# A change to a kernel

A Trainium2 kernel in Tile. Each change is traced through the code before it is run; then its result is given, and at the end why.

## The inputs

From the reference program:

~~~python
D_MODEL = 1024
BATCH = 1
SEQ = 256
DEPTH = 2
CTX_LEN = 256
GRID_W = 64
EPS = 1e-6
N_MOD = 9
D_FF = 2816
FNET_GROUPS = 4
FNET_GROUP_DIM = 128
FNET_DIM = FNET_GROUPS * FNET_GROUP_DIM
NA_HEADS = 8
NA_HEAD_DIM = 64
NA_DIM = NA_HEADS * NA_HEAD_DIM
NA_KH = 8
NA_KW = 16
AB_IN_DIM = FNET_DIM + 3 * NA_DIM
AB_OUT_DIM = FNET_DIM + NA_DIM
MLA_HEADS = 8
MLA_NOPE = 128
MLA_ROPE = 64
MLA_V = 128
MLA_Q_RANK = 384
MLA_KV_RANK = 128
MLA_IN_DIM = MLA_Q_RANK + MLA_KV_RANK + MLA_ROPE
ROPE_BASE = 10000.0
Q_BLOCK = 128
N_EVEN = (DEPTH + 1) // 2
N_ODD = DEPTH // 2
DEPTH_2 = 1
ATTN_GROUPS = ((128, 1), (512, 4), (2048, 16))
N_ATTN_GROUPS = 3
HEADS_PER_GROUP = 8
HEAD_DIM_A = 64
ATTN_GROUP_WIDTH = HEADS_PER_GROUP * HEAD_DIM_A
ATTN_QKV_WIDTH = N_ATTN_GROUPS * ATTN_GROUP_WIDTH
DN_HEADS = 8
DN_HEAD_DIM = 128
DN_WIDTH = DN_HEADS * DN_HEAD_DIM
CONV_WIDTH = 4
CHUNK = 64
N_EXPERT_GROUPS = 4
EXPERTS_PER_GROUP = 4
N_EXPERTS = N_EXPERT_GROUPS * EXPERTS_PER_GROUP
def setup_inputs(seed=0):
    out = dict(first_inputs(seed))
    for name, value in second_inputs(seed + 1).items():
        if name != "x":
            out[name + "_2"] = value
    return out
def setup_inputs(seed=0):
    import zlib
    import numpy as np
    out = dict(_drawn_inputs(seed))
    spreads = {}
    factors = {'norm_g': 3.672,
     'ab_rpb': 8.0,
     'mla_g_q': 8.0,
     'mla_g_kv': 8.0,
     'q_norm_2': 5.176,
     'k_norm_2': 8.0,
     'dn_out_norm_2': 2.88,
     'b_router_group_2': 5.364,
     'b_router_expert_2': 8.0,
     'norm_ple_2': 18.278}
    for name, (base, spread) in spreads.items():
        noise = np.random.default_rng([zlib.crc32(name.encode()), seed]).standard_normal(out[name].shape)
        drawn = base * np.exp(spread * noise) if base else spread * noise
        out[name] = __import__('jax').numpy.asarray(drawn.astype(out[name].dtype))
    for name, factor in factors.items():
        out[name] = (out[name] * factor).astype(out[name].dtype)
    return out
~~~

## The kernel

This version passes the check below. Parts that the changes do not touch are left out, as marked.

~~~python
import math
from contextlib import ExitStack
import numpy as np
import concourse.bass as bass
import concourse.tile as tile
from concourse import mybir
from concourse._compat import with_exitstack
F32 = mybir.dt.float32
F32R = mybir.dt.float32r
AF = mybir.ActivationFunctionType
ALU = mybir.AluOpType
AX = mybir.AxisListType
PSUM = bass.MemoryType.PSUM
D = 1024
KD = 8
S = 256
EPS = 1e-6
# ... lines 18 to 30 left out
    off, arrays, at = {}, [], 0
# ... lines 32 to 37 left out
def _constants():
# ... lines 39 to 42 left out
    base = _pack(dict(ident=np.eye(128), ones=np.ones((128, 128)), sel=sel))
# ... lines 44 to 69 left out
    triu = (i[:, None] <= i[None]).astype(np.float32)
    late = np.where(i[:, None] <= i[None], 0, NEG)
    levels = []
    for lv in range(7):
        b = 1 << lv
        levels.append((i[:, None] // (2 * b) == i[None] // (2 * b)) & ((i[:, None] // b) % 2 == 0) & ((i[None] // b) % 2 == 1))
    pick1, pick2 = np.zeros((2, 128, 96))
# ... lines 77 to 83 stand in the diff
CONST = _constants()
def _cols(a):
    return np.asarray(a, np.float32).reshape(-1, 128).T
def _rows(a):
    return np.broadcast_to(np.asarray(a, np.float32).reshape(1, -1), (128, np.size(a)))
def layout(i):
    conv = np.asarray(i["conv_w_2"])[0].reshape(4, 24, 128).transpose(2, 1, 0).reshape(128, 96)
# ... lines 91 to 106 left out
    out = {"vecs": vecs, "bias": b, "xt": xt, "pt": np.asarray(i["p_2"])[0, 0].T,
# ... lines 108 to 130 left out
class Stream:
    RAW = 3
    PARTS = 6
    HALF = 1024
# ... lines 135 to 149 left out
    def _source(self, i, e=0):
        name, idx, k0, kn, c0, cn = self.order[i][:6]
        src = self.tensors[name]
        for j in idx:
            src = src[j]
        if self.order[i][-1] == "pair":
            src = src[k0 + e]
            k0 = 0
        return src[k0 * 128:(k0 + kn) * 128, :].rearrange("(k p) c -> p k c", p=128), kn, c0, cn
    def _load(self, i, e):
        rows, kn, c0, cn = self._source(i, e)
# ... lines 161 to 163 left out
        if kind is None or kind == "pair":
            nc.sync.dma_start(out=t[:, 0:kn * cn].rearrange("p (k c) -> p k c", k=kn), in_=rows[:, :, c0:c0 + cn])
        elif kind == "twice":
            v = t[:, 0:2 * kn * cn].rearrange("p (k r c) -> p k r c", k=kn, r=2)
            for r in range(2):
                nc.sync.dma_start(out=v[:, :, r, :], in_=rows[:, :, c0:c0 + cn])
        else:
            h0, hn, d0, dn = kind
            v = t[:, 0:kn * hn * dn].rearrange("p (k h d) -> p k h d", k=kn, h=hn)
            for k in range(kn):
                nc.sync.dma_start(out=v[:, k], in_=rows[:, k, :].rearrange("p (h d) -> p h d", d=192)[:, h0:h0 + hn, d0:d0 + dn])
# ... lines 175 to 187 left out
        per = max(1, self.HALF // cn)
        return cn, per, [(k, min(per, kn - k)) for k in range(0, kn, per)]
    def _split(self, i, u, eng):
        cn, per, units = self._units(i)
        k, n = units[u][0] * cn, units[u][1] * cn
        if eng is None and u in self.aside:
            eng = self.nc.gpsimd
        self.parts.setdefault(i, []).append(self.split(self.raw[i, 0][:, k:k + n], n, eng))
    def split(self, r, n, eng=None):
        hi, lo = [self.pool.tile([128, self.HALF], F32R, tag=t, bufs=self.PARTS, name=t) for t in ("hi", "lo")]
        self.nc.scalar.copy(hi[:, 0:n], r)
        (eng or self.nc.vector).tensor_tensor(out=lo[:, 0:n], in0=r, in1=hi[:, 0:n].bitcast(F32), op=ALU.subtract)
        return hi, lo
    def _whole(self, i, e):
        place = self.wide[i, e]
        if place != "r":
            rows, kn, c0, cn = self._source(i, e)
            n = {"h": 1, "p": 2, "s": 4, "x": 4}[place]
            t = []
            for h in range(n):
                if place == "p":
                    t.append(self.pool.tile([128, self.HALF], F32, tag=("hi", "lo")[h], bufs=self.PARTS, name="whole"))
# ... lines 210 to 213 left out
                self.nc.sync.dma_start(out=t[h].rearrange("p (k c) -> p k c", c=min(w, cn)),
                                       in_=rows[:, k:k + max(1, w // cn), c0 + c:c0 + c + min(w, cn)])
# ... lines 216 to 246 left out
    def take(self, *key, held=0):
# ... lines 248 to 261 left out
        cn, per, units = self._units(i)
        halves = self.parts.pop(i)
        assert len(halves) == len(units)
        def part(k, c, w=128):
            hi, lo = halves[k // per]
            o = (k % per) * cn + c
            return hi[:, o:o + w], lo[:, o:o + w]
# ... lines 269 to 273 left out
    def add(self, gen, after=None):
# ... lines 275 to 310 left out
class Build:
    def __init__(self, ctx, tc, t, out, orders, stop=None):
        self.ctx, self.tc, self.t, self.out, self.stop = ctx, tc, t, out, stop
        self.nc = nc = tc.nc
        self.V, self.A, self.G, self.P = nc.vector, nc.scalar, nc.gpsimd, nc.tensor
        self.keep = ctx.enter_context(tc.tile_pool(name="keep", bufs=1))
# ... lines 317 to 326 left out
    def t1(self, shape, tag, bufs=2, dt=F32):
        return self.tmp.tile(shape, dt, tag=tag, bufs=bufs, name=tag)
# ... lines 329 to 331 left out
        self.A.dma_start(out=c, in_=self.t["k_" + name])
# ... lines 333 to 340 left out
    def dot(self, o, lhsT, rhs, start=True, stop=True, **k):
        self.P.matmul(o, lhsT, rhs, start=start, stop=stop, **k)
    def tt(self, out, a, b, op, eng=None):
        (eng or self.V).tensor_tensor(out=out, in0=a, in1=b, op=op)
# ... lines 345 to 351 left out
        self.V.scalar_tensor_tensor(out=out, in0=a, scalar=s, in1=b, op0=op0, op1=op1)
# ... lines 353 to 357 left out
    def act(self, out, a, f, **k):
        self.A.activation(out=out, in_=a, func=f, **k)
    def split(self, hi, lo, src, bias=None):
# ... lines 361 to 379 left out
    def ada_first(self, pool, halves, raws):
# ... lines 381 to 391 left out
        def fetch():
            rows = pool.tile([128, 512], F32, tag="rows", bufs=1, name="rows")
# ... lines 394 to 418 left out
    def ada(self, pool, l, ms, streams, pace):
# ... lines 420 to 428 left out
        def fold(acc):
            f = pool.tile([128, 512], F32, tag="fold", bufs=1, name="fold")
            half = slice(0, 64), slice(64, 128)
# ... lines 432 to 436 left out
        def reduce(m, n, f):
# ... lines 438 to 441 left out
            if len(streams) == 2:
                red = self.mods[:, at, :, 4 * n:4 * n + 4].rearrange("p s k -> p k s")
                bias = self.vec("ada_b", at * 8 + 4 * n, 4).unsqueeze(2).to_broadcast([128, 4, 2])
            else:
                red = self.mods[:, at, streams[0], :].rearrange("p (n k) -> p k n", n=2)
                bias = self.vec("ada_b", at * 8, 8).rearrange("p (n k) -> p k n", n=2)
# ... lines 448 to 480 left out
    def squares(self, acc, k, src, scale=None, last=3):
# ... lines 482 to 496 left out
        self.V.reciprocal(out=r, in_=r)
# ... lines 498 to 542 left out
        def after(d, s=None):
# ... lines 544 to 555 left out
        n.after, n.start, n.first = after, start, first
# ... lines 557 to 562 left out
        n.both = lambda k: (n.h[0][:, k, :], n.h[1][:, k, :])
# ... lines 564 to 575 left out
    def add_to_x(self, o, d, s, gate):
        for i in BOTH if s is None else (s,):
            c = slice(i * 256, i * 256 + 256)
            src = o[:, c] if s is None else o
            self.stt(self.xs[i][:, d], src, gate[:, i, d:d + 1], self.xs[i][:, d], ALU.mult, ALU.add)
    def outputs(self, take, kn, act, gate, nxt, both, k_at=0):
# ... lines 582 to 615 left out
    def ffn(self, l, j, nm, streams, nxt):
        both = len(streams) == 2
# ... lines 618 to 628 left out
        with self.tc.tile_pool(name="ffn", bufs=1) as ap:
# ... lines 630 to 632 left out
            def act(g, u, h, lo, pair=False):
                sg = ap.tile([128, 512], F32, tag="sg", bufs=2, name="sg")
                self.act(sg, g, AF.Silu)
                self.mul(sg, sg, u)
                self.split(h, lo, sg.rearrange("p (b n) -> p b n", b=2) if pair else sg)
# ... lines 638 to 691 left out
    def softmax(self, s, p, scale=1.0):
        mx = self.t1([128, 1], "mx", 4)
        self.V.tensor_reduce(out=mx, in_=s, axis=AX.X, op=ALU.max, negate=True)
# ... lines 695 to 697 left out
        self.act(p, s, AF.Exp, bias=mx, scale=scale, accum_out=sm)
        rc = self.t1([128, 1], "rc", 4)
        self.V.reciprocal(out=rc, in_=sm)
# ... lines 701 to 730 left out
    def start(self, s):
# ... lines 732 to 739 left out
        self.A.dma_start(out=self.x, in_=xv[:, :, 0:256])
        self.ident, self.ones = self.kb("ident"), self.kb("ones")
        self.eps = self.keep.tile([128, 1], F32, name="eps")
# ... lines 743 to 756 left out
    def first_block(self):
        with self.tc.tile_pool(name="ada0", bufs=1) as pool:
# ... lines 759 to 804 left out
    def fourier_na(self, nm, nxt):
        with self.tc.tile_pool(name="mix", bufs=1) as mp:
# ... lines 807 to 852 left out
            def attend(hb, st):
                nk, k0 = (4, 0) if st == 0 else (2, 256)
                bias = {}
                def load_bias(h):
                    if st == 0:
                        bias[h] = mp.tile([128, 2, S], F32, tag="bias", bufs=2, name="bias")
# ... lines 859 to 868 left out
                def apply(h, pt):
# ... lines 870 to 873 left out
                    c = slice(st * 256, st * 256 + 256)
# ... lines 875 to 883 left out
            def fourier():
                for g in range(4):
                    for st in BOTH:
# ... lines 887 to 891 left out
                        self.A.copy(z, o.rearrange("p (b c) -> p b c", b=2))
# ... lines 893 to 899 left out
            def second(st, g, z):
# ... lines 901 to 905 left out
                c = slice(st * 256, st * 256 + 256)
# ... lines 907 to 927 left out
    def mla(self, nm, nxt):
        with self.tc.tile_pool(name="mla", bufs=1) as mp:
# ... lines 930 to 938 left out
            def rope(v):
# ... lines 940 to 942 left out
                a = self.t1([128, 256], "y", 3)
# ... lines 944 to 946 left out
            def norm_q():
                yield 0, 800
                r = yield from self.rstd(acc_q, 256, 384)
                for b in range(3):
                    self.stt(cq[:, b, :], cq[:, b, :], self.vec("g_q", b), r, ALU.mult, ALU.mult)
# ... lines 952 to 954 left out
            def norm_kv(s):
                c = slice(256 * s, 256 * s + 256)
                yield 0, 800
                r = yield from self.rstd(acc_k[:, c], 256, 128)
                self.stt(ckv[:, c], ckv[:, c], self.vec("g_kv"), r, ALU.mult, ALU.mult)
# ... lines 960 to 964 left out
            for b in range(2):
                self.A.copy(cq[:, b, :], o[b])
# ... lines 967 to 970 left out
            self.A.copy(cq[:, 2, :], o[0])
            self.squares(acc_q, 2, cq[:, 2, :])
            gq = self.side.add(norm_q())
            self.A.copy(ckv[:, 0:256], o[1])
# ... lines 975 to 979 left out
            self.A.copy(kr[:, 0:256], o[0])
            o = self.lanes(self.mm())
            self.main(self.project(w1, 1, 8, nm.get(1), 256, o, b_at=1))
            self.A.copy(ckv[:, 256:512], o[0])
# ... lines 984 to 987 left out
            self.A.copy(kr[:, 256:512], o[0])
# ... lines 989 to 996 left out
            for b in range(2):
                self.A.copy(qr[:, 2 * b:2 * b + 2, :], o[b].rearrange("p (b n) -> p b n", b=2))
# ... lines 999 to 1001 left out
            for i in range(2):
# ... lines 1003 to 1005 left out
                for b in range(2):
                    self.A.copy(qn[:, 4 * i + 2 * b:4 * i + 2 * b + 2, :], o[b].rearrange("p (b n) -> p b n", b=2))
# ... lines 1008 to 1011 left out
            for b in range(8):
                o = self.mm()
                self.dot3(o, w(0, b * 128), (kh, kl), True, True)
                (self.A.copy if b % 2 else self.V.tensor_copy)(kn[:, b, :], o)
                self.side.advance(640)
            w = self.W.take("mla_w_uv", (0,), 0, 1, 0, D)
            for c in range(2):
                for b in range(4):
                    o = self.mm()
                    ts = slice(b * 128, b * 128 + 128)
                    self.dot3(o, (kh[:, ts], kl[:, ts]), w(0, c * 512, 512), True, True)
                    (self.A.copy if b % 2 else self.V.tensor_copy)(vt[:, b, c * 512:c * 512 + 512], o)
# ... lines 1024 to 1026 left out
            scale = 192 ** -0.5
            def heads(hs, i, ps):
                def scores(h, qb, p):
                    r = slice(64 * (h % 2), 64 * (h % 2) + 64)
                    qs = slice(qb * 128, qb * 128 + 128)
# ... lines 1032 to 1034 left out
                    self.softmax(s, p, scale)
# ... lines 1036 to 1047 left out
            self.outputs(lambda d, held: self.W.take("mla_w_o", (0,), 0, 8, d * 128, 256, held=held), 8,
                         lambda k: (oh[:, k, :], ol[:, k, :]), lambda: self.mods[:, 14], nxt, False)
    def second_block(self):
        with self.tc.tile_pool(name="two", bufs=1) as tp:
            self.tp = tp
            self.k2 = self.load_const(tp, "two")
            self.w_route = tp.tile([128, KD, 20], F32, name="w_route")
# ... lines 1055 to 1062 stand in the diff
                return tuple(t[:, k, :] for t in self.h2t)
            self.h2 = h2
            tags = {"s": "s2", "x": "x4", "h": "h2l"}
            bufs = {"s": self.NS, "x": 4, "h": 1}
            self.W.spare = lambda n: tp.tile([128, 512 if n in "sx" else 2048], F32, tag=tags[n], bufs=bufs[n], name="whole")
            self.mixer2()
            if self.stopped("mix2"):
                return
# ... lines 1071 to 1076 left out
    def h2_tiles(self):
        self.h2t = [self.tp.tile([128, KD, 256], F32R, tag=n, bufs=1, name=n) for n in ("h2h", "h2l")]
    def last_squares(self, d):
        xd = self.x[:, d]
        self.squares(self.acc1[:, 0:256], d, xd, last=KD - 2)
        self.squares(self.acc2[:, 0:256], d, xd, scale=self.vec("final_g", d), last=KD - 2)
    def raw_h(self, gain, between=()):
        lo = [self.slotr("rl") for _ in range(4)]
        hi = [self.pair(F32R) for _ in range(4)]
        for k in range(KD):
            xk = self.x[:, k]
            h = hi[k // 2][:, k % 2, :]
            self.act(h, xk, AF.Identity, scale=gain(k))
            self.stt(lo[k // 2][:, k % 2, :], xk, gain(k), h.bitcast(F32), ALU.mult, ALU.subtract)
            for f in between[k:k + 1]:
                f()
        return lambda k: (hi[k // 2][:, k % 2, :], lo[k // 2][:, k % 2, :])
# ... lines 1094 to 1098 left out
    def fill_h(self, gain, r):
        hh, hl = self.h2t
        ys = {}
        for k in range(KD + 1):
            if k < KD:
                ys[k] = self.t1([128, 256], "y", 3)
                self.stt(ys[k], self.x[:, k], gain(k), r, ALU.mult, ALU.mult)
# ... lines 1106 to 1109 left out
    def double_norm(self, gg, box):
        self.h2n = 0
        eps2 = self.t1([128, 1], "eps2", 1)
        self.V.memset(eps2, EPS * EPS)
        yield 0, 1500
        self.stt(self.acc2[:, 0:256], self.acc1[:, 0:256], EPS, self.acc2[:, 0:256], ALU.mult, ALU.add)
# ... lines 1116 to 1120 left out
        r = self.t1([128, 512], "rstd")
        r2, r1 = r[:, 0:256], r[:, 256:512]
        self.act(r2, o[:, 0:256], AF.Sqrt, scale=1.0 / D, bias=eps2)
        self.V.reciprocal(out=r2, in_=r2)
        box.append(r2)
        self.act(r1, o[:, 256:512], AF.Sqrt, scale=1.0 / D, bias=self.eps)
# ... lines 1127 to 1129 left out
        self.V.reciprocal(out=r1, in_=r1)
        for k in range(KD):
            xk = self.x[:, k]
            self.stt(xk, xk, self.vec("final_g", k), r1, ALU.mult, ALU.mult)
            yield 0, 1200
    NS = 26
    def slot(self, name):
        return self.tp.tile([128, 512], F32, tag="s2", bufs=self.NS, name=name)
    def slot2(self, name):
        return self.slot(name).rearrange("p (b n) -> p b n", b=2)
    def pair(self, dt=F32):
        return self.tp.tile([128, 2, 256], dt, tag="xc", bufs=4, name="xc")
    def slotr(self, name):
        return self.tp.tile([128, 2, 256], F32R, tag="s2", bufs=self.NS, name=name)
    def pick(self, name, i):
        return self.k2(name)[:, 31 - i:95 - i]
    def columns(self, rows, n, factor=None):
        t = self.t1([128, 256], "y", 3)[0:n]
        if factor is None:
            self.A.copy(t, rows)
        else:
            self.mul(t, rows, factor)
        yield 0, 900
        o = self.bg()
        for b in range(2):
# ... lines 1155 to 1172 stand in the diff
        self.main(self.project(w, 2, 8, h or self.h2, 256, self.lanes(o)))
        return o.rearrange("p (b n) -> p b n", b=2) if whole else self.lanes(o)
    def mixer2(self):
        tp = self.tp
        gg = self.t1([128, KD], "gg", 1)
        self.mul(gg, self.vec("final_g", 0, 8), self.vec("norm_mix", 0, 8))
        raw = self.raw_h(lambda k: gg[:, k:k + 1], [lambda: None] * 3 + [lambda: self.last_squares(6), lambda: self.last_squares(7)])
        r = []
        norm = self.side.add(self.double_norm(gg, r))
        self.oa = [[tp.tile([128, 2, 256], F32R, tag="x4", bufs=4, name="oa") for _ in range(2)] for _ in range(2)]
# ... lines 1183 to 1189 left out
        self.W.aside = ()
        self.merge()
    def attn_half(self, hq, raw_h, r):
        rows = self.bg("rows")
        raw = {}
        sums = []
# ... lines 1196 to 1203 stand in the diff
            for g in range(3):
                t = raw[qk, g] = self.slot2("qk")
                sq = self.slot2("sq")
                if hq == qk == 0:
                    o = self.cols2(g * 512, raw_h, True)
                    self.side.until(lambda: r)
                    self.mul(t, o, r[0].unsqueeze(1).to_broadcast([128, 2, 256]))
                    self.act(sq, t, AF.Square)
                else:
                    o = self.cols2(qk * 1536 + g * 512 + hq * 256)
                    for b in range(2):
                        self.A.copy(t[:, b, :], o[b])
                        self.act(sq[:, b, :], t[:, b, :], AF.Square)
                prev = self.side.add(row_sums(sq, qk * 6 + g * 2), after=prev)
# ... lines 1218 to 1220 left out
        norm = self.side.add(self.qk_norm(rows, raw, hat), after=prev)
        def place(g, t):
            yield 0, 500
            x = self.bg("vx")
            for b in range(2):
                for f in range(2):
                    self.P.transpose(x[:, (2 * b + f) * 128:(2 * b + f + 1) * 128], t[:, f, b * 128:b * 128 + 128], self.ident)
            yield 430, 300
            for b in range(2):
                xb = x[:, b * 256:b * 256 + 256]
                if g == 0:
                    self.A.copy(vv[b][:, 0:256], xb)
                elif g == 1:
                    self.A.copy(vx[b][0:64, 0, :], xb[0:64])
                    self.A.copy(vx[b][64:128, 1, :], xb[64:128])
                else:
                    self.A.copy(vx[b][64:128, 0, :], xb[0:64])
                    self.A.copy(vx[b][0:64, 1, :], xb[64:128])
        placed = None
        for g in range(3):
            o = self.cols2(3072 + g * 512 + hq * 256)
            t = self.slot2("v0")
            for b in range(2):
                self.A.copy(t[:, b, :].rearrange("p (r j) -> p j r", r=4), o[b].rearrange("p (j r) -> p j r", r=4))
            placed = self.side.add(place(g, t), after=placed)
        self.side.finish(norm, placed)
        for hb in range(2):
# ... lines 1248 to 1255 stand in the diff
        for qk in range(2):
            for g in range(3):
# ... lines 1258 to 1264 stand in the diff
                    yield 107, 300
    def attend2(self, hq, hb, hat, vv, vx):
        mask = self.k2("amask").rearrange("p (b n) -> p b n", b=2)
        def scores(hs, qb, p):
            r = slice(64 * hs, 64 * hs + 64)
            s = self.bg("s")
            qs = slice(qb * 128, qb * 128 + 128)
            self.dot(s[:, 0:256], hat[0, 0][r, hb, qs], hat[1, 0][r, hb, :])
            for c in range(2):
                cs = slice(qb * 128 + c * 64, qb * 128 + c * 64 + 64)
# ... lines 1275 to 1279 left out
        def apply(hs, pt):
            r = slice(64 * hs, 64 * hs + 64)
            hc = slice((2 * hb + hs) * 64, (2 * hb + hs) * 64 + 64)
            ov = self.bg("ov")
            for qb in range(2):
# ... lines 1285 to 1287 left out
                for c in range(2):
                    cs = slice(qb * 128 + 64 * c, qb * 128 + 64 * c + 64)
# ... lines 1290 to 1293 left out
        return self.attention([(hs, qb) for hs in range(2) for qb in range(2)], scores, apply,
                              lambda: self.tp.tile([128, 3, 256], F32, tag="pt2", bufs=2, name="pt"),
                              lambda: self.slot("p")[:, 0:384], 3, self.bg, (860, 320, 1290, 3000))
    def beta_alpha(self):
# ... lines 1298 to 1303 left out
        t = lambda n: self.tp.tile([128, 2, 8], F32, name=n)
        self.beta, self.gcum, self.bexp, self.g = t("beta"), t("gcum"), t("bexp"), t("g")
        tmps = [t(n) for n in ("sy", "sa", "se", "ss", "sz")]
        ea = self.tp.tile([128, 8], F32, name="ea")
        self.side.add(self.decays(o[0:16, 0:256], tmps, ea))
    def decays(self, rows, tmps, ea):
        y, a, e, s, z = tmps
        g = self.g
        ov = yield from self.columns(rows, 16)
        self.act(self.beta, ov[:, :, 0:8], AF.Sigmoid)
        self.add(y, ov[:, :, 8:16], self.vec("dt_bias", 0, 8).unsqueeze(1).to_broadcast([128, 2, 8]))
        self.stt(a, y, -1.0, y, ALU.mult, ALU.min)
# ... lines 1316 to 1319 left out
        self.V.reciprocal(out=s, in_=s)
# ... lines 1321 to 1323 left out
        self.ts(a, z, 1.0 / (2 * n + 1), ALU.mult, 1.0 / (2 * n - 1), ALU.add)
# ... lines 1325 to 1331 left out
        self.stt(a, a, 2.0, y, ALU.mult, ALU.add)
        self.stt(g, a, -1.0, ea.unsqueeze(1).to_broadcast([128, 2, 8]), ALU.mult, ALU.mult)
        yield 0, 1000
        o = self.bg()
        for ch in range(2):
            self.dot(o[:, ch * 8:ch * 8 + 8], self.k2("triu"), g[:, ch, :])
        self.V.tensor_copy(self.gcum, o[:, 0:16].rearrange("p (c h) -> p c h", c=2))
        self.act(self.bexp, self.gcum, AF.Exp)
        self.stt(self.bexp, self.bexp, -1.0, self.beta, ALU.mult, ALU.mult)
        self.done.add("decays")
        yield 860, 500
    def conv_silu(self, o, blk, y):
        w = lambda j: self.vec("conv", blk * 4 + j)
        self.ts(y, o, w(3), ALU.mult)
        for j in (2, 1, 0):
            d = 3 - j
            self.stt(y[:, d:256], o[:, 0:256 - d], w(j), y[:, d:256], ALU.mult, ALU.add)
        self.act(y, y, AF.Silu)
    def delta_half(self, hq):
        t = {}
        st = [dict(), dict()]
# ... lines 1353 to 1360 stand in the diff
            t[name] = []
            rows = self.bg("rows") if name != "v" else None
            for i in range(2):
                blk = part * 8 + hq * 4 + 2 * i
                o = self.cols2(4608 + blk * 128)
                y = self.slot2(name)
                t[name].append(y)
                for b in range(2):
                    self.conv_silu(o[b], blk + b, y[:, b, :])
                if rows is not None:
                    sq = self.slot2("sq")
                    self.act(sq, y, AF.Square)
                    last = self.side.add(row_sums(rows, sq, i), after=last)
            if name != "v":
                last = self.side.add(self.l2(rows, t[name], 128.0 if name == "q" else 1.0, (name, hq)), after=last)
            if name == "k":
                for ch in range(2):
                    self.side.add(self.delta_inverse(hq, ch, t, st[ch]))
        for i in range(2):
            o = self.cols2(7680 + (4 * hq + 2 * i) * 128)
            self.z.append(self.pair())
            for b in range(2):
# ... lines 1383 to 1404 stand in the diff
        yield 0, 300
    def h4(self, t):
        return t.rearrange("p (h n) -> p h n", h=4)
    @staticmethod
    def part(tiles, j, ch):
        return tiles[j // 2][:, j % 2, ch * 128:ch * 128 + 128]
    def delta_inverse(self, hq, ch, t, st):
        H = range(4)
        P, V, A, G, h4, part = self.P, self.V, self.A, self.G, self.h4, self.part
        hd = lambda j: 4 * hq + j
        blk = lambda t, j: t[:, j * 128:j * 128 + 128]
# ... lines 1416 to 1418 left out
        for j in H:
            self.dot(blk(gb, j), self.g[:, ch, hd(j):hd(j) + 1].to_broadcast([128, 128]), self.k2("triu"))
        dt = self.slot("dt")
        for j in H:
            self.stt(blk(dt, j), blk(gb, j), self.gcum[:, ch, hd(j):hd(j) + 1], self.k2("late"), ALU.subtract, ALU.min)
        self.act(dt, dt, AF.Exp)
        st["dt"] = dt
        if ch == 0:
            tl = self.tp.tile([128, 4], F32, tag="tail", bufs=2, name="tail")
# ... lines 1428 to 1434 left out
        for j in H:
            self.dot(blk(kk, j), part(k, j, ch), part(k, j, ch))
        yield 1700, 1500
        bb = self.bg("bb")
        for j in H:
            self.dot(blk(bb, j), self.beta[:, ch, hd(j):hd(j) + 1].to_broadcast([128, 128]), self.ident)
        at = self.slot("A")
        self.mul(at, dt, bb)
        self.mul(at, at, kk)
        lev = self.k2("levels").rearrange("p (l n) -> p l n", l=7)
        lm = lambda i: lev[:, i, :].unsqueeze(1).to_broadcast([128, 4, 128])
        tt = self.slot("TT")
        self.mul(h4(tt), h4(at), lm(0))
        self.sub(h4(tt), self.ident.unsqueeze(1).to_broadcast([128, 4, 128]), h4(tt))
        def masked(l):
            m = self.slot("M")
            G.tensor_tensor(out=h4(m), in0=h4(at), in1=lm(l), op=ALU.mult)
# ... lines 1452 to 1454 left out
        for l in range(1, 7):
            o = self.bg()
            for j in H:
                P.transpose(blk(o, j), blk(tt, j), self.ident)
            T = self.slot("T")
            A.copy(T, o)
            yield 430, 900
            o = self.bg("z")
            for j in H:
                self.dot(blk(o, j), blk(m, j), blk(T, j))
            z = self.slot("Z")
            A.copy(z, o)
# ... lines 1467 to 1470 left out
            for j in H:
                self.dot(blk(o, j), blk(z, j), blk(tt, j))
# ... lines 1473 to 1475 left out
    def delta_out(self, hq, t, st):
        H = range(4)
        P, V, A, h4, part = self.P, self.V, self.A, self.h4, self.part
        blk = lambda t, j: t[:, j * 128:j * 128 + 128]
# ... lines 1480 to 1483 left out
        for ch in range(2):
            o = self.bg()
            for j in H:
                P.transpose(blk(o, j), part(v, j, ch), self.ident)
            s = h4(self.slot("vb"))
            for j in H:
                A.mul(s[:, j, :], blk(o, j), col(self.beta, ch, j))
# ... lines 1491 to 1494 left out
        for j in H:
            P.transpose(blk(o, j), part(k, j, 0), self.ident)
        kt = h4(self.slot("kt"))
        for j in H:
            A.mul(kt[:, j, :], blk(o, j), st[0]["tail"][:, j:j + 1])
        yield 430, 600
        for ch in range(2):
            qk = self.bg("qk")
            for j in H:
                self.dot(blk(qk, j), part(k, j, ch), part(q, j, ch))
            self.mul(st[ch]["dt"], st[ch]["dt"], qk)
# ... lines 1506 to 1508 left out
        for j in H:
            self.mul(blk(qd, j), blk(qd, j), part(q, j, 1))
        qd = h4(qd)
        yield from self.wait(lambda: "tt" in st[0])
        def four(name, lhs, rhs, evict=None):
            o = self.bg()
            for j in H:
                self.dot(blk(o, j), lhs(j), rhs(j))
            if evict is None:
                s = h4(self.slot(name))
                A.copy(s, h4(o))
# ... lines 1520 to 1525 left out
        def resid(o):
            for j in H:
                self.stt(vb[1][:, j, :], o[:, j, :], col(self.bexp, 1, j), vb[1][:, j, :], ALU.mult, ALU.add)
# ... lines 1529 to 1533 left out
        ot, sqs = [], []
        for i in range(2):
# ... lines 1536 to 1539 left out
                self.dot(o[:, b * 256 + 128:b * 256 + 256], s1[:, j, :], qd[:, j, :], True, False)
                self.dot(o[:, b * 256 + 128:b * 256 + 256], new1[:, j, :], st[1]["at"][:, j, :], False, True)
            ot.append(self.slot2("ot"))
            A.copy(ot[i], o.rearrange("p (b n) -> p b n", b=2))
            sqs.append(self.slot2("sq"))
            self.act(sqs[i], ot[i], AF.Square)
            yield 1280, 0
# ... lines 1547 to 1563 stand in the diff
            yield 215, 600
    def merge(self):
        pairs = lambda n, name: [(self.slotr(name), self.slotr(name)) for _ in range(n)]
        at = lambda ps: lambda k: (ps[k // 2][0][:, k % 2, :], ps[k // 2][1][:, k % 2, :])
        pa, gb, tp = [], [], self.tp
        for d in range(0, KD, 2):
            o = self.cols2(8720 + d * 128)
# ... lines 1571 to 1585 left out
        bp, mp = pairs(4, "bp"), []
        for k in range(0, KD, 2):
            self.split(bp[k // 2][0], bp[k // 2][1], self.z[k // 2])
        for d in range(0, KD, 2):
# ... lines 1590 to 1595 left out
            mp += pairs(1, "mp")
            self.split(mp[-1][0], mp[-1][1], sg)
        self.acc3 = self.acc()
        sq = lambda d: [self.squares(self.acc3[:, 0:256], k, self.x[:, k], last=KD - 2) for k in (d, d + 1)]
        for d in range(0, KD, 2):
            w = self.W.take("w_out_2", (0,), 0, 8, d * 128, 256)
            if d:
                sq(d - 2)
# ... lines 1604 to 1608 left out
        self.late_squares = lambda: sq(KD - 2)
    def route(self, lg):
        V = self.V
        t = lambda n, *w: self.tp.tile([128, 2, *w], F32, name=n)
        wide = lambda a, *w: a.unsqueeze(3).to_broadcast([128, 2, *w])
        rank, chosen = t("rank", 5, 4), t("chosen", 4, 4)
        over, same = [self.t1([128, 256], "yp", 2)[:, 0:160] for _ in range(2)]
        flat = lambda a: a.rearrange("p b g e -> p (b g) e")
        pairs = lambda a: a.rearrange("p (g i j) -> p g i j", i=4, j=4)
        this, other = flat(lg).unsqueeze(3).to_broadcast([128, 10, 4, 4]), flat(lg).unsqueeze(2).to_broadcast([128, 10, 4, 4])
        self.tt(pairs(over), other, this, ALU.is_gt)
        self.tt(pairs(same), other, this, ALU.is_equal)
        earlier = self.k2("earlier").rearrange("p (i j) -> p i j", i=4).unsqueeze(1).to_broadcast([128, 10, 4, 4])
        self.mul(pairs(same), pairs(same), earlier)
        self.add(over, over, same)
        V.tensor_reduce(out=flat(rank), in_=pairs(over), axis=AX.X, op=ALU.add)
# ... lines 1625 to 1627 left out
        yield chosen, V.scalar_tensor_tensor(out=chosen, in0=rank[:, :, 1:5, :], scalar=2.0, in1=fg, op0=ALU.is_lt, op1=ALU.mult).ins
        m, m2, s2, f1, f2 = t("m", 5), t("m2", 4), t("second", 4, 4), t("f1", 4, 4), t("f2", 4, 4)
        V.tensor_reduce(out=m, in_=lg, axis=AX.X, op=ALU.max)
        self.ts(f1, rank[:, :, 1:5, :], 0.0, ALU.is_equal)
        self.ts(f2, rank[:, :, 1:5, :], 1.0, ALU.is_equal)
        self.stt(s2, f1, NEG, lg[:, :, 1:5, :], ALU.mult, ALU.add)
        V.tensor_reduce(out=m2, in_=s2, axis=AX.X, op=ALU.max)
        comb = t("comb", 12, 4)
        V.memset(comb[:, :, 4:8, :], 0.0)
        e, den, w1, w2 = t("e", 8), t("den", 1), t("w1", 4), t("w2", 4)
        self.tt(e[:, :, 0:4], lg[:, :, 0, :], m[:, :, 0:1].to_broadcast([128, 2, 4]), ALU.subtract)
        self.sub(e[:, :, 4:8], m2, m[:, :, 1:5])
        self.act(e, e, AF.Exp)
        V.tensor_reduce(out=den, in_=e[:, :, 0:4], axis=AX.X, op=ALU.add)
        self.ts(w1, e[:, :, 4:8], 1.0, ALU.add)
        self.mul(w1, w1, den.to_broadcast([128, 2, 4]))
        V.reciprocal(out=w1, in_=w1)
# ... lines 1645 to 1652 left out
    def weights(self, comb, n):
        x = self.bg()
        for tb in range(2):
            self.P.transpose(x[0:48, tb * 128:tb * 128 + 128], comb[:, tb].rearrange("p g e -> p (g e)"), self.ident)
        rr = self.rows(x[0:48, 0:256], 48)
        yield 215, 1000
        cb = []
# ... lines 1660 to 1666 stand in the diff
        return lambda e: cb[e // 2][:, e % 2, :].unsqueeze(1).to_broadcast([128, 2, 256])
    def places(self, chosen):
        V = self.V
        at = self.tp.tile([128, 2, 16], F32, name="at")
        chosen = chosen.rearrange("p b g e -> p b (g e)")
        o = self.bg()
        self.dot(o[:, 0:16], self.k2("triu"), chosen[:, 0])
        self.dot(o[:, 16:32], self.k2("triu"), chosen[:, 1], True, False)
# ... lines 1675 to 1677 left out
        for g in range(4):
            p = self.slotr("put")
            for b in range(2):
                self.tt(p[:, b, :].rearrange("p (e s) -> p e s", e=4), self.k2("places").unsqueeze(1).to_broadcast([128, 4, CAP]),
                        at[:, b, 4 * g:4 * g + 4].unsqueeze(2).to_broadcast([128, 4, CAP]), ALU.is_equal)
            yield p
        most = self.tp.tile([128, 1], F32, name="most")
        V.tensor_reduce(out=most, in_=at.rearrange("p b e -> p (b e)"), axis=AX.X, op=ALU.max)
        top, number = self.tp.tile([1, 1], F32, name="top"), self.tp.tile([1, 1], mybir.dt.int32, name="number")
        o = self.bg()
        self.P.transpose(o[0:1, 0:128], most, self.ident)
        V.tensor_reduce(out=top, in_=o[0:1, 0:128], axis=AX.X, op=ALU.max)
        V.tensor_copy(number, top)
# ... lines 1691 to 1693 left out
    def expert_up(self, e, h, r=None):
# ... lines 1695 to 1699 left out
        if r is not None:
            self.side.until(lambda: r)
            wide = r[0].unsqueeze(1).to_broadcast([128, 2, 256])
# ... lines 1703 to 1724 left out
    def ple_values(self):
        pr, h, l = self.slot2("pr"), self.slotr("ph"), self.slotr("pl")
        self.G.dma_start(out=pr, in_=self.t["pt"].rearrange("(k p) n -> p k n", p=128))
# ... lines 1728 to 1731 left out
        for d in range(0, KD, 2):
# ... lines 1733 to 1737 left out
            self.A.copy(self.pe[-1], o.rearrange("p (b n) -> p b n", b=2))
            yield
    def experts(self):
        tp, P, A = self.tp, self.P, self.A
# ... lines 1742 to 1744 left out
        for k in range(KD):
            if k % 2 == 0:
                xg.append(self.pair())
            self.act(xg[-1][:, k % 2], self.x[:, k], AF.Identity, scale=self.vec("norm_ffn", k))
# ... lines 1749 to 1752 left out
        r = tp.tile([128, 2], F32, name="r_tok")
        for k in range(KD):
            if k == 6:
                for b in range(2):
                    self.dot(o2[:, b:b + 1], self.acc3[:, b * 128:b * 128 + 128], self.ones[:, 0:1], b == 0, skip_group_check=True)
                self.act(r, o2[:, 0:2], AF.Sqrt, scale=1.0 / D, bias=self.eps)
                self.V.reciprocal(out=r, in_=r)
# ... lines 1760 to 1762 left out
        lg = tp.tile([128, 2, 5, 4], F32, name="lg")
        for b in range(2):
            self.stt(lg[:, b].rearrange("p g e -> p (g e)"), o[:, b * 20:b * 20 + 20], r[:, b:b + 1], self.vec("b_route", 0, 20),
                     ALU.mult, ALU.add)
# ... lines 1767 to 1769 left out
        for c in range(2):
            for b in range(2):
                o = self.mm()
                for k in range(4):
                    P.transpose(o[:, k * 128:k * 128 + 128], xg_at(4 * c + k, b), self.ident)
                hi, lo = [tp.tile([128, 512], F32R, tag="s2", bufs=self.NS, name="ht") for _ in range(2)]
                self.act(hi, o, AF.Identity, scale=r[:, b:b + 1])
                with self.tc.issue_after(last):
                    self.stt(lo, o, r[:, b:b + 1], hi.bitcast(F32), ALU.mult, ALU.subtract)
                ht[0][b][c], ht[1][b][c] = hi, lo
# ... lines 1780 to 1790 left out
        def gather(g):
            got[g] = tp.tile([128, KD, 256], F32, tag=("h2h", "h2l")[g % 2], bufs=1, name="got")
            for k in range(0, KD, 2):
# ... lines 1794 to 1800 left out
                (self.V.tensor_copy if k % 4 else A.copy)(got[g][:, k:k + 2, :], o.rearrange("p (j n) -> p j n", j=2))
        st = [{} for _ in range(8)]
        at_q = lambda q: (q // 2, (q % 2) * 128)
        def back_of(q):
            g, c0 = at_q(q)
            pw = self.t1([128, 256], "sq", 4).rearrange("p (b s) -> p b s", b=2)
            for b in range(2):
                self.G.tensor_tensor(out=pw[:, b].rearrange("p (e s) -> p e s", e=2),
                                     in0=put[g][:, b, c0:c0 + 128].bitcast(F32).rearrange("p (e s) -> p e s", e=2),
                                     in1=flat[:, b, 2 * q:2 * q + 2].unsqueeze(2).to_broadcast([128, 2, CAP]), op=ALU.mult)
            x = self.mm()
            for b in range(2):
                P.transpose(x[:, b * 128:b * 128 + 128], pw[:, b], self.ident)
            st[q]["ws"] = ws = tp.tile([128, 1], F32, tag="ws", bufs=2, name="ws")
            self.V.tensor_reduce(out=ws, in_=x[:, 0:256], axis=AX.X, op=ALU.add)
            st[q]["back"] = back = tp.tile([128, 256], F32R, tag=("back", "pt2")[q // 2 % 2], bufs=2, name="back")
# ... lines 1817 to 1828 left out
        def act(q):
            st[q]["t"] = t = self.t1([128, 256], "y", 3)
            o = st[q].pop("o")
            self.act(t, o[:, 0:256], AF.Silu)
            self.stt(t, t, st[q].pop("ws"), o[:, 256:512], ALU.mult, ALU.mult)
        def turn(q):
            x, t = self.mm(), st[q].pop("t")
            for f in range(2):
                P.transpose(x[:, f * 128:f * 128 + 128], t[:, f * 128:f * 128 + 128], self.ident)
            st[q]["th"] = self.t1([128, 256], "y", 3)
            A.copy(st[q]["th"], x[:, 0:256])
# ... lines 1840 to 1934 left out
    def all(self):
        with self.tc.tile_pool(name="hp", bufs=1) as self.hp:
# ... lines 1937 to 1962 left out
~~~

## The check

Each version is built for the chip and then run in the instruction-level simulator with its race detector on. The run must end, and the outputs must be finite and agree with the reference within bounds. A version can fail by a data race, a semaphore race, a deadlock, NaN or inf, wrong values, a read of memory that it has not written, or a refusal by the build. The simulator fills memory that was never written with NaN and refuses most reads of bytes that still belong to an earlier tile. Tile gives a tile its slot at its first write; tiles of one tag take their slots in the order in which the code first writes them, while other ready work may be reordered; a deadlock over slots is found when the kernel is built. The race detector takes semaphore waits and drains, with what follows from them, as order. Queue order serves between TensorE's matmuls and transposes, except in the row-tile case below; on another engine it does not order a compute instruction's write after an earlier compute instruction's read, whatever the distance. It also counts as data races, when nothing orders them, two engines on one PSUM bank and 32-partition quadrant, reads included; two matmuls from different row tiles of one tiling mode into one bank and quadrant; and two Pool instructions in which different Q7 cores both read or both write the same 16 partitions, the cores being counted from each operand's start partition. A wait on an engine's compute instruction covers its earlier compute instructions. Most reads of SBUF or PSUM bytes last written under another tensor's name are refused, padding included.

## Change 1, to the kernel above

~~~diff
--- before.py
+++ after.py
@@ -77,7 +77,7 @@
     pick1[:, [31, 63]] = 1
     pick2[0:64, [31, 63]] = 1
     pick2[64:128, [32, 64]] = 1
-    rsc = np.tile(np.repeat([[1.0, 64 * EPS], [1.0 / 64, EPS]], (12, 20), 0), (4, 1))
+    rsc = np.tile(np.repeat([[1.0, 64 * EPS], [1.0 / 64, EPS]], (6, 26), 0), (4, 1))
     places = np.tile(np.arange(1, CAP + 1), (128, 1))
     two = _pack(dict(amask=amask, triu=triu, places=places, earlier=np.tile(np.tril(np.ones((4, 4)), -1).reshape(1, 16), (128, 1)), late=late, levels=np.stack(levels, 1), pick2=pick2, pick1=pick1, rsc=rsc))
     return dict(base=base, mix=mix, mla=mla, two=two)
@@ -1055,8 +1055,8 @@
             self.A.dma_start(out=self.w_route, in_=self.t["w_route"])
             self.h2_tiles()
             self.h2n = KD
-            self.pairs = tp.tile([64, 32], F32R, name="pairs")
-            for i in (0, 32):
+            self.pairs = tp.tile([128, 32], F32R, name="pairs")
+            for i in range(0, 128, 32):
                 self.A.copy(self.pairs[i:i + 32, :], self.ident[i:i + 32, i:i + 32])
             def h2(k):
                 self.side.until(lambda: self.h2n > k)
@@ -1155,18 +1155,22 @@
             self.P.transpose(o[:, b * n:b * n + n], t[:, b * 128:b * 128 + 128], self.ident[0:n, 0:n])
         yield 107, 300
         return o[:, 0:2 * n].rearrange("p (b n) -> p b n", b=2)
-    def rows(self, src, n=64):
+    def rows(self, src, n=128):
         rr = self.slotr("rr")[0:n, 0, :]
         self.A.copy(rr, src)
-        self.V.tensor_tensor(out=rr[32:n], in0=src[32:n], in1=rr[32:n].bitcast(F32), op=ALU.subtract)
+        for at in range(0, n, 64):
+            lo = slice(at + 32, min(at + 64, n))
+            self.V.tensor_tensor(out=rr[lo], in0=src[lo], in1=rr[lo].bitcast(F32), op=ALU.subtract)
         return rr
-    def spread(self, o, rr, i, n=64):
-        self.dot(o, self.pairs[0:n, i:i + 1].to_broadcast([n, 128]), rr)
-    def spread2(self, o, rr, i):
+    def spread(self, o, rr, i, b=0, n=64):
+        half = slice(64 * b, 64 * b + n)
+        self.dot(o, self.pairs[half, i:i + 1].to_broadcast([n, 128]), rr[half])
+    def spread2(self, o, rr, i, b):
         r = self.tp.tile([128, 128], F32R, tag="rb", bufs=3, name="rb")
-        self.G.tensor_copy(out=r[0:64, :].rearrange("p (w c) -> p w c", w=2),
-                           in_=self.pairs[:, i:i + 2].bitcast(F32).unsqueeze(2).to_broadcast([64, 2, 64]))
-        self.dot(o, r[0:64, :], rr)
+        half = slice(64 * b, 64 * b + 64)
+        self.G.tensor_copy(out=r[half, :].rearrange("p (w c) -> p w c", w=2),
+                           in_=self.pairs[half, i:i + 2].bitcast(F32).unsqueeze(2).to_broadcast([64, 2, 64]))
+        self.dot(o, r[half, :], rr[half])
     def cols2(self, c0, h=None, whole=False):
         w = self.W.take("w_in_2", (0,), 0, 8, c0, 256)
         o = self.mm()
@@ -1196,8 +1200,7 @@
         def row_sums(sq, blk):
             yield 0, 900
             for b in range(2):
-                self.dot(rows[0:64, 0:256], self.pick("pick2", 2 * (blk + b)), sq[:, b, :],
-                         blk + b == 0, blk + b == 11)
+                self.dot(rows[64 * b:64 * b + 64, 0:256], self.pick("pick2", blk), sq[:, b, :], blk == 0, blk == 10)
             yield 860, 0
         prev = None
         for qk in range(2):
@@ -1248,8 +1251,8 @@
             self.side.add(self.attend2(hq, hb, hat, vv, vx))
     def qk_norm(self, rows, raw, hat):
         yield 0, 300
-        rr = self.t1([128, 256], "y", 3)[0:64]
-        self.act(rr, rows[0:64, 0:256], AF.Sqrt, scale=self.k2("rsc")[0:64, 0:1], bias=self.k2("rsc")[0:64, 1:2])
+        rr = self.t1([128, 256], "y", 3)
+        self.act(rr, rows[:, 0:256], AF.Sqrt, scale=self.k2("rsc")[:, 0:1], bias=self.k2("rsc")[:, 1:2])
         self.V.reciprocal(out=rr, in_=rr)
         rr = self.rows(rr)
         yield 0, 3400
@@ -1258,7 +1261,7 @@
                 t = hat[qk, g] = self.slot2("hat")
                 for b in range(2):
                     o = self.bg()
-                    self.spread2(o[:, 0:256], rr, 2 * (qk * 6 + g * 2 + b))
+                    self.spread2(o[:, 0:256], rr, qk * 6 + g * 2, b)
                     self.stt(t[:, b, :].rearrange("p (r j) -> p j r", r=4),
                              raw[qk, g][:, b, :].rearrange("p (j r) -> p j r", r=4), self.vec("k_norm" if qk else "q_norm"),
                              o[:, 0:256].rearrange("p (j r) -> p j r", r=4), ALU.mult, ALU.mult)
@@ -1353,8 +1356,7 @@
         def row_sums(rows, sq, i):
             yield 0, 900
             for b in range(2):
-                j = 2 * i + b
-                self.dot(rows[0:64, 0:256], self.pick("pick1", j), sq[:, b, :], j == 0, j == 3)
+                self.dot(rows[64 * b:64 * b + 64, 0:256], self.pick("pick1", i), sq[:, b, :], i == 0, i == 1)
             yield 860, 0
         last = None
         for name, part in (("k", 1), ("q", 0), ("v", 2)):
@@ -1383,22 +1385,22 @@
                 self.act(self.z[2 * hq + i][:, b, :], o[b], AF.Silu)
         self.side.add(self.delta_out(hq, t, st))
     def l2(self, rows, tiles, mult, flag):
-        rr = self.t1([128, 256], "y", 3)[0:64]
+        rr = self.t1([128, 256], "y", 3)
         if mult == 1.0:
-            bias = self.eps[0:64]
+            bias = self.eps
         else:
             e = self.t1([128, 1], "e128", 1)
             self.V.memset(e, mult * EPS)
-            bias = e[0:64]
+            bias = e
         yield 0, 300
-        self.act(rr, rows[0:64, 0:256], AF.Sqrt, scale=mult, bias=bias)
+        self.act(rr, rows[:, 0:256], AF.Sqrt, scale=mult, bias=bias)
         self.V.reciprocal(out=rr, in_=rr)
         rr = self.rows(rr)
         yield 0, 3400
         for i in range(2):
             o = self.bg()
             for b in range(2):
-                self.spread(o[:, 256 * b:256 * b + 256], rr, 2 * i + b)
+                self.spread(o[:, 256 * b:256 * b + 256], rr, i, b)
             self.mul(tiles[i], tiles[i], o.rearrange("p (b n) -> p b n", b=2))
             yield 215, 400
         self.done.add(flag)
@@ -1547,17 +1549,18 @@
         yield 0, 1000
         rows = self.bg("rows")
         for j in H:
-            self.dot(rows[0:64, 0:256], self.pick("pick1", j), sqs[j // 2][:, j % 2, :], j == 0, j == 3)
+            at = 64 * (j % 2)
+            self.dot(rows[at:at + 64, 0:256], self.pick("pick1", j // 2), sqs[j // 2][:, j % 2, :], j < 2, j > 1)
         yield 1700, 300
-        rr = self.t1([128, 256], "y", 3)[0:64]
-        self.act(rr, rows[0:64, 0:256], AF.Sqrt, scale=1.0 / 128, bias=self.eps[0:64])
+        rr = self.t1([128, 256], "y", 3)
+        self.act(rr, rows[:, 0:256], AF.Sqrt, scale=1.0 / 128, bias=self.eps)
         V.reciprocal(out=rr, in_=rr)
         rr = self.rows(rr)
         yield 0, 3400
         for i in range(2):
             o = self.bg()
             for b in range(2):
-                self.spread(o[:, 256 * b:256 * b + 256], rr, 2 * i + b)
+                self.spread(o[:, 256 * b:256 * b + 256], rr, i, b)
             self.stt(ot[i], ot[i], self.vec("dn_norm"), o.rearrange("p (b n) -> p b n", b=2), ALU.mult, ALU.mult)
             z = self.z[2 * hq + i]
             self.mul(z, z, ot[i])
@@ -1660,7 +1663,7 @@
         for e in range(0, n, 2):
             o = self.bg("cb")
             for b in range(2):
-                self.spread(o[:, b * 256:b * 256 + 256], rr, e + b, 48)
+                self.spread(o[:, b * 256:b * 256 + 256], rr, e + b, n=48)
             cb.append(self.slot2("cb"))
             self.A.copy(cb[-1], o.rearrange("p (b n) -> p b n", b=2))
             yield 215, 100
~~~

### Trace

1. Hunks, in order.
- `rsc`: repeat counts (12, 20) become (6, 26); still 32 rows tiled 4 times.
- `self.pairs`: [64, 32] becomes [128, 32] F32R; four ScalarE copies instead of two.
- `rows`: default n = 128; the subtract runs per 64-partition half.
- `spread`: new `b`; `pairs[half]` and `rr[half]` start at partition 64·b.
- `spread2`: new `b`; the GpSimd copy and the matmul use `half` of the "rb" tile.
- `attn_half.row_sums`: output `rows[64*b:64*b+64, 0:256]`, pick index `blk`, new start/stop flags.
- `qk_norm`: Sqrt and reciprocal over 128 partitions; `spread2` index `qk*6+g*2`, with `b`.
- `delta_half.row_sums`: the same split, pick index `i`.
- `l2`: 128 partitions; `spread(o[:, 256*b:...], rr, i, b)`.
- `delta_out`: row sums split by `j % 2`; the same `spread` call.
- `weights`: 48 passed as `n=48`, so b = 0.

2. `pairs`. Copies at i = 0, 32, 64, 96 write `ident[i:i+32, i:i+32]`, so `pairs[p, c]` = 1 where p % 32 == c. All 128 partitions are written under that name before any read. The old tile already reserved its bytes on every partition, so SBUF use is unchanged.

3. Attention row sums. `blk = qk*6 + g*2` takes 0, 2, 4, 6, 8, 10. `pick` gives `k2(name)[:, 31-i:95-i]`, 64 columns. At blk = 0, columns 31 and 63 of `pick2` (partitions 0:64) land in output rows 0 and 32, and columns 32 and 64 (partitions 64:128) in rows 1 and 33. At blk = 4 the rows are 4, 36, 5, 37; at blk = 10 they are 10, 42, 11, 43.
Do two open groups in one bank clear each other's bits? b = 0 writes quadrants 0–1 and b = 1 quadrants 2–3. Both start at `blk == 0`. A starting matmul clears written-bits only in the quadrants it writes, so the b = 1 start leaves the b = 0 group intact. Both contract over all 128 partitions, so they are column tiles of one row tile and queue order serves. `blk == 10` closes both groups.

4. `rsc`. q now occupies rows 0–5 of each 32 and k rows 6–11; counts (6, 26) put the switch at row 6, and the tiling by 4 repeats this at 32, 64 and 96. The Sqrt reads `rows[:, 0:256]`: each M = 64 starting matmul overwrote all 64 of its rows, zeros included, so nothing unwritten is read. Both biases, `64 * EPS` and `EPS`, are positive, so the reciprocal of an empty row stays finite.

5. `rows(rr)`, n = 128. The copy writes all 128 partitions rounded. at = 0 gives `lo` = 32:64; at = 64 gives 96:128. Each half holds hi in its first quadrant and the remainder in its second, matching the duplicate rows of step 3. `in0` and `in1` start on the same partition, 32 or 96, so both SBUF inputs share a quadrant. For `weights`, n = 48: one trip, `lo` = 32:48, the old slice.

6. `spread2`. For b = 1 the copy reads `pairs[64:128, i:i+2]` and writes `r[64:128]`; input and output share a start partition, and `dot(o, r[half, :], rr[half])` has both operands starting at 64, a legal tile row. Column i selects rows 64+i and 96+i, hi plus lo. Values agree with step 3 for i = 0, 4, 10.
Do row tiles 0 and 64 meet in a bank? `o = self.bg()` stands inside `for b in range(2)`, so each matmul has its own tile. The body of `bg` is left out; if a bank is handed out again, the new write follows the `stt` read of the earlier tile, which itself waited for the earlier matmul.
Do two Pool instructions clash over 16 partitions? The check counts cores from the operand's start. A b = 0 copy uses cores 0–3 on partitions 0–63, a b = 1 copy cores 0–3 on 64–127. Every read of `pairs[64:80]` is core 0, in every b = 1 call. With "rb" bufs = 3 a slot alternates halves, and those partitions are disjoint. Other Pool work touches other tiles, so no pair qualifies.

7. Delta row sums. i = 0 starts both halves, i = 1 stops them; `pick1` at i puts the full-partition sum in rows i and 32+i of half b. In `delta_out`: j = 0 (at 0, pick 0, start), j = 1 (at 64, pick 0, start), j = 2 (at 0, pick 1, stop), j = 3 (at 64, pick 1, stop). Quadrants are disjoint as in step 3. `self.eps` and `e` are [128, 1] tiles; `memset(e, ...)` covers all of `e`, while the write of `self.eps` is left out.

8. `l2`, the `spread` loop. Here `o = self.bg()` stands outside the b loop:
`self.spread(o[:, 256 * b:256 * b + 256], rr, i, b)`.
`o` is rearranged as two blocks of 256 fp32, 512 columns × 4 bytes = 2 KiB, one bank. At i = 0, b = 0: lhsT `pairs[0:64, 0:1]` broadcast to [64, 128], rhs `rr[0:64]`, row tile 0, output partitions 0–127, columns 0–255. At b = 1: lhsT `pairs[64:128, 0:1]`, rhs `rr[64:128]`, row tile 64, output partitions 0–127, columns 256–511. Both have K = 64 and M = 128, one tiling mode, and write all four quadrants of the same bank.
Does anything order them? They are neighbours on TensorE with no `yield` between. Both read the `rr` and `pairs` finished earlier; neither consumes the other's result, and the only reader of `o`, `self.mul(tiles[i], ...)`, comes after both. Tile gives two TensorE instructions queue order only. The Trainium skill, "PSUM — Partial Sum Buffer", states that different row tiles must not access one bank at once and that such writes, of one tiling mode, into one bank and quadrant raise the collision error; disjoint columns do not separate them. Before the change both matmuls used partitions 0:64, a single row tile. The check names this pair as a data race, and i = 1 repeats it.

9. `delta_out` has the same loop: one `o`, b = 0 and b = 1 from row tiles 0 and 64. The same race recurs there, later than the `l2` of "k". `weights` keeps b = 0 with n = 48 for both matmuls, one row tile, which queue order covers.

10. Weighing. Indices, flags, constants and coverage are consistent, and every new operand starts on a quadrant boundary, so neither a build refusal nor wrong values follows from the printed lines. The fault of step 8 is present on every schedule and should be met first at `l2` for "k" with hq = 0, i = 0, then in `delta_out`. The forecast is a data race, reported as a PSUM bank conflict between row tiles.

Verdict before the run: it fails with a data race (chance of passing: 6 in 100).

### Result

The version failed with a data race.

~~~text
PsumBankConflict: PSUM bank conflict (core 0): PE WRITE(bg_16425) and the earlier PE WRITE(bg_16425) both use PSUM bank 2, partitions 0-31, and nothing orders them: the earlier instruction is PE instruction #10243 and engine PE is only synchronized with PE instructions through #10196. PSUM collision: two Tensor Engine matmuls from different row tiles (stationary operands at SBUF partitions 0 and 64, tiling mode 64x128) write the same PSUM bank quadrant (partitions 0-127 and 0-127) without ordering. The PE array runs different row tiles of one tiling mode concurrently; on trn2 this is NRT error 1004 (PSUM_COLLISION) at 4 or more fp32 columns per matmul and silently wrong sums at 1-2 columns.
Prior Instruction I-16426 :  PE Matmult wait:S[DVE_49]>=1886 out=[dt.float32@bg_16425_set:[[512, 128], [1, 256]]] in=[dt.float32r@rr_16388_set:[[512, 64], [1, 256]], dt.float32r@pairs_14249_set:[[32, 64], [0, 128]]] start_tensor_calc=True stop_tensor_calc=True tile_size=(64, 128) tile_position=(0, 0) 
Current Instruction I-16427 :  PE Matmult wait:S[DVE_49]>=1887 out=[dt.float32@bg_16425_set+256:[[512, 128], [1, 256]]] in=[dt.float32r@rr_16388_set+32768:[[512, 64], [1, 256]], dt.float32r@pairs_14249_set+2048:[[32, 64], [0, 128]]] start_tensor_calc=True stop_tensor_calc=True tile_size=(64, 128) tile_position=(64, 0)  update:S[PE_49]++1
~~~

## Trying a fix

Steps 8 and 9 found this fault: bg_16425 in bank 2 is the shared `o`, and matmuls I-16426 and I-16427 write columns 0 and 256 from tile positions (0, 0) and (64, 0). Each row tile needs its own PSUM tile, in `l2` and in `delta_out`.

~~~diff
--- before.py
+++ after.py
@@ -1399,8 +1399,8 @@
         yield 0, 3400
         for i in range(2):
-            o = self.bg()
-            for b in range(2):
-                self.spread(o[:, 256 * b:256 * b + 256], rr, i, b)
-            self.mul(tiles[i], tiles[i], o.rearrange("p (b n) -> p b n", b=2))
+            for b in range(2):
+                o = self.bg()
+                self.spread(o[:, 0:256], rr, i, b)
+                self.mul(tiles[i][:, b, :], tiles[i][:, b, :], o[:, 0:256])
             yield 215, 400
         self.done.add(flag)
@@ -1559,8 +1559,8 @@
         yield 0, 3400
         for i in range(2):
-            o = self.bg()
-            for b in range(2):
-                self.spread(o[:, 256 * b:256 * b + 256], rr, i, b)
-            self.stt(ot[i], ot[i], self.vec("dn_norm"), o.rearrange("p (b n) -> p b n", b=2), ALU.mult, ALU.mult)
+            for b in range(2):
+                o = self.bg()
+                self.spread(o[:, 0:256], rr, i, b)
+                self.stt(ot[i][:, b, :], ot[i][:, b, :], self.vec("dn_norm"), o[:, 0:256], ALU.mult, ALU.mult)
             z = self.z[2 * hq + i]
             self.mul(z, z, ot[i])
~~~

Each matmul now has its own `bg` tile, and a reused bank waits for the VectorE read, which waited for the earlier matmul. The same halves are multiplied by the same rows. The patch adds `bg` allocations, but each is consumed before the next is requested and none spans a `yield`, so a slot deadlock is unlikely. The left-out body of `bg` and faults after this first stop remain the risk; a pass is likely. Chance of passing: 88 in 100.

The patched version passed the check.

The pass confirms that a separate `bg` tile per b, in `l2` and in `delta_out`, removes the conflict; it does not test either hunk alone, and the patched version was not run on a chip. The patch cures the fault and keeps the 128-partition rows. It gives up the single two-block VectorE instruction and the shared bank per i. That a reused bank waits for the VectorE read rests on the left-out body of `bg`.

## Why change 1 failed

The deciding rule stands in the check's description and in the Trainium skill, "PSUM — Partial Sum Buffer": different row tiles of one tiling mode must not write one bank and quadrant at once, and disjoint columns do not help. In the earlier kernel both calls of `spread` in a pair read from partition 0, one row tile, which queue order covers. A chip would be harmed too: at 256 columns per matmul the collision error is raised.

The trace in hindsight. Step 8 decided it, and the run bears it out. One inference of step 6 does not hold: it clears other Pool work because that work touches other tiles, but the check's rule names partitions, not tiles. A b = 1 copy puts core 0 on partitions 64–79, which core 4 serves in a Pool instruction over all 128 partitions. Neither run reports such a pair, and the patched version keeps these half-partition copies.

The second fault, the same loop in `delta_out` (step 9), was mended in the same try, so no run shows it alone. That `l2` for "k" is met first is likely; the message names no caller.

Step 6 rested on the left-out body of `bg`, and step 7 on the left-out write of `self.eps`. The patched version keeps the 128-partition read of `self.eps` and passes, which settles that doubt for the simulator.

To carry over. When a change moves a matmul's operands to another start partition with K below 128, find every caller that writes several such matmuls into one PSUM tile. Matmuls from different row tiles of one tiling mode that would write one bank and 32-partition quadrant need separate banks or quadrants, a wait or an explicit drain between them, or operands moved to one row tile, be it the same start partition as before the change or a full-height contraction with zeros selecting the half.
